# A change to a kernel

A Trainium2 kernel in raw Bass. Each change is traced through the code before it is run; then its result is given, and at the end why.

## The inputs

From the reference program:

~~~python
D_MODEL = 1024
BATCH = 1
SEQ = 512
DEPTH = 2
N_META = 16
BLOCK_Q = 128
MIX_WIDTH = D_MODEL // 2
V_HEAD_DIM = 64
MLA_HEADS = MIX_WIDTH // V_HEAD_DIM
QK_NOPE_DIM = 64
QK_ROPE_DIM = 32
QK_HEAD_DIM = QK_NOPE_DIM + QK_ROPE_DIM
Q_LORA_RANK = 3 * D_MODEL // 8
KV_LORA_RANK = D_MODEL // 4
ROPE_BASE = 10000.0
CONV_WIDTH = MIX_WIDTH
CONV_K = 3
S5_WIDTH = MIX_WIDTH
S5_GROUP = 16
S5_GROUPS = S5_WIDTH // S5_GROUP
S5_STATE = 64
N_BRANCH = 3
D_FF = 128 * ((8 * D_MODEL // 3 + 127) // 128)
ALPHA = (2.0 * DEPTH) ** 0.25
BETA = (8.0 * DEPTH) ** -0.25
LN_EPS = 1e-5
RMS_EPS = 1e-6
IN_SPLITS = (Q_LORA_RANK, KV_LORA_RANK, QK_ROPE_DIM, CONV_WIDTH, CONV_WIDTH, CONV_WIDTH, S5_WIDTH, N_BRANCH * D_MODEL)
D_IN = sum(IN_SPLITS)
kernel_name = "hybrid_mla_shortconv_s5_deepnorm_macaron"
~~~

The reference program's inputs, by name, type and shape:

~~~text
x: float32 [1, 512, 1024]
meta: float32 [16, 1024]
ffn1_w_gate: float32 [2, 1024, 2816]
ffn1_w_up: float32 [2, 1024, 2816]
ffn1_w_down: float32 [2, 2816, 1024]
ln1_g: float32 [2, 1024]
ln1_b: float32 [2, 1024]
w_in: float32 [2, 1024, 5792]
mla_q_norm_g: float32 [2, 384]
mla_w_uq: float32 [2, 384, 768]
mla_kv_norm_g: float32 [2, 256]
mla_w_ukv: float32 [2, 256, 1024]
mla_w_o: float32 [2, 512, 1024]
conv_w: float32 [2, 3, 512]
conv_b: float32 [2, 512]
conv_w_out: float32 [2, 512, 1024]
s5_a_re: float32 [2, 32, 64]
s5_a_im: float32 [2, 32, 64]
s5_log_dt: float32 [2, 32]
s5_b_re: float32 [2, 32, 64, 16]
s5_b_im: float32 [2, 32, 64, 16]
s5_c_re: float32 [2, 32, 16, 64]
s5_c_im: float32 [2, 32, 16, 64]
s5_d: float32 [2, 32, 16]
s5_w_glu: float32 [2, 512, 512]
s5_b_glu: float32 [2, 512]
s5_w_out: float32 [2, 512, 1024]
w_o: float32 [2, 1024, 1024]
ln2_g: float32 [2, 1024]
ln2_b: float32 [2, 1024]
ffn2_w_gate: float32 [2, 1024, 2816]
ffn2_w_up: float32 [2, 1024, 2816]
ffn2_w_down: float32 [2, 2816, 1024]
ln3_g: float32 [2, 1024]
ln3_b: float32 [2, 1024]
~~~

## The kernel

This version passes the check below. Parts that the changes do not touch are left out, as marked.

~~~python
import numpy as np
import concourse.bass as bass
from concourse import mybir
from contextlib import ExitStack
P = 128
D_MODEL, SEQ, DEPTH, N_META = 1024, 512, 2, 16
L = SEQ + N_META
HALF = L // 2
MIX = D_MODEL // 2
HEADS, NOPE, ROPE, VDIM = 8, 64, 32, 64
QKD = NOPE + ROPE
QR, KVR = 3 * D_MODEL // 8, D_MODEL // 4
CONV_K = 3
GROUP, GROUPS, STATE = 16, 32, 64
D_FF = P * ((8 * D_MODEL // 3 + P - 1) // P)
ALPHA = (2.0 * DEPTH) ** 0.25
LN_EPS, RMS_EPS = 1e-5, 1e-6
KD, NF, MT = D_MODEL // P, D_FF // P, MIX // P
TC = 8
NC = L // TC
CL_EARLY = 3
HC = NC // 2
PAIRS = GROUPS // 2
QT = [(i * P, min(P, L - i * P)) for i in range((L + P - 1) // P)]
NQ = len(QT)
VREG = (NQ - 1) * P
C_CKV = QR
C_KR = QR + KVR
C_XBAR = C_KR + ROPE
C_B = C_XBAR + MIX
C_C = C_B + MIX
C_U = C_C + MIX
C_G = C_U + MIX
KR_AT = 64
SLOTS = 4
RAW = 2
TURN_AT = 6
AHEAD = SLOTS - 1
DOWN_CUT = [(0, 6), (6, 6), (12, 5), (17, 5)]
FFN_CH = 2 * NF + 4 * KD
# ... lines 41 to 43 left out
B_CONV = B_M1 + N_M1
B_V = B_CONV + 3 * MT
B_GLU = B_V + 2
B_HEAD = B_GLU + MT
B_MERGE = B_HEAD + 2 * HEADS
B_WO = B_MERGE + 6 * KD
B_FFN2 = B_WO + KD
CH = B_FFN2 + FFN_CH
assert CH % SLOTS == 0 and not (B_M1 | B_HEAD | B_MERGE | B_WO | B_FFN2) % SLOTS
ARENA_WORDS = 53100
PC_LN = 0
PC_QG, PC_KG = 48, 51
PC_CW, PC_CB = 53, 65
PC_GB, PC_D = 69, 73
PC_N = 77
TWO_PI_INV = float(np.float32(1 / (2 * np.pi)))
PI_A = 6.28125
PI_B = float(np.float32(np.round((2 * np.pi - PI_A) * 2 ** 20) / 2 ** 20))
PI_C = float(np.float32(2 * np.pi - PI_A - PI_B))
ROUND = 12582912.0
SIN_MAX = 3.1415925
class Steps:
    def __init__(self, eng, sem, layer, per_layer):
        self.eng, self.sem, self.base, self.per_layer = eng, sem, layer * per_layer, per_layer
        self.n, self.it, self.size, self.start = 0, None, 0, 0
    def done(self, ins):
        ins.then_inc(self.sem, 1)
        self.n += 1
        self.wait()
    def wait(self):
        at = self.base + self.n
        if self.it is not None:
            at = at + self.it * self.size
        self.eng.wait_ge(self.sem, at)
    def enter(self, it, size):
        self.it, self.size, self.start = it, size, self.n
    def leave(self, times):
        assert self.n - self.start == self.size, (self.n, self.start, self.size)
        self.n = self.start + self.size * times
        self.it = None
    def close(self):
        assert self.n == self.per_layer, (self.n, self.per_layer)
def build(nc, t):
    f32, f32r = mybir.dt.float32, mybir.dt.float32r
    ALU, ACT, AX = mybir.AluOpType, mybir.ActivationFunctionType, mybir.AxisListType
    ds = bass.ds
    ctx = ExitStack()
    with ctx:
        UNIT = L * 4
        base = (nc.sbuf_base + 31) // 32 * 32
        ctx.enter_context(nc.sbuf_tensor("arena", [P, ARENA_WORDS], f32))
        top = [base]
        def at(name, shape, dt, offset):
            return nc.alloc_sbuf_tensor_at(name, shape, dt, offset=offset)
        def new(name, shape, dt=f32):
            n = 4
            for s in shape[1:]:
                n *= s
            off = top[0]
            top[0] += (n + 31) // 32 * 32
            return at(name, shape, dt, off), off
# ... lines 105 to 112 left out
        U = lambda k: m0 + k * UNIT
        stat, stat_off = new("stat", [P, 5, L])
# ... lines 115 to 154 left out
        X = at("s5_state", [P, 2, PAIRS, NC], f32, U(31))
        K = at("s5_toeplitz", [P, MT, TC, P], f32, U(19))
# ... lines 157 to 166 left out
        V = at("v", [P, NQ, HEADS * VDIM], f32, U(35))
        PT = at("probs_T", [P, NQ, L], f32, U(40))
        pr = at("probs", [P, 2, L], f32, U(45))
        qT = at("q", [P, 2, L], f32, U(47))
        kT = at("k", [P, 2, L], f32, U(49))
        vb = at("v_head", [P, 2, NQ, VDIM], f32, stat_off + 3 * UNIT)
        conv_u = at("conv_u", [P, L + 2], f32, stat_off + UNIT)
        mh = at("mix_hi", [P, KD, L], f32r, U(0))
        ml = at("mix_lo", [P, KD, L], f32r, U(36))
        mlf = at("mix_rest", [P, KD, L], f32, U(36))
        s5p = at("s5_params", [P, 12, PAIRS], f32, stat_off)
        tmp = at("s5_tmp", [P, 4, 512], f32, stat_off)
        ghf, yhf, ohf, mhf = (v.bitcast(f32) for v in (gh, yh, oh, mh))
        kvh3, kvl3 = (v[:, 0:2 * L].rearrange("p (k t) -> p k t", k=2) for v in (kvh, kvl))
        ps = ctx.enter_context(nc.psum_tensor("ps", [P, 8, 512], f32))
        pair = lambda k: ps[:, 2 * k:2 * k + 2, 0:HALF]
        two = lambda ap: ap.rearrange("p (h t) -> p h t", h=2)
        def sem(name):
            return ctx.enter_context(nc.semaphore(name))
        w_loaded = [sem(f"w_loaded{s}") for s in range(RAW)]
        w_rounded, w_split, chunk_done = sem("w_rounded"), sem("w_split"), sem("chunk_done")
        const_in, out_written, x_ready = sem("const_in"), sem("out_written"), sem("x_ready")
        tile_in = [sem(f"tile_in{k}") for k in range(KD)]
        par_in, s5p_in, b_in, c_in = sem("par_in"), sem("s5p_in"), sem("b_in"), sem("c_in")
        dve_step, act_step, passed = sem("dve_step"), sem("act_step"), sem("passed")
        silu_done, hid_done = sem("silu_done"), sem("hid_done")
        z_taken, ln_sums, ln_stat = sem("z_taken"), sem("ln_sums"), sem("ln_stat")
        ln_square, ln_mean_sq = sem("ln_square"), sem("ln_mean_sq")
        ln_var, ln_sd, ln_scaled, ln_hi = sem("ln_var"), sem("ln_sd"), sem("ln_scaled"), sem("ln_hi")
        dt_done, trig_in, trig_done, s5_half = sem("dt_done"), sem("trig_in"), sem("trig_done"), sem("s5_half")
        m1_taken, lf_ready, lf_turned, lf_taken, cl_ready, f_ready = (
            sem("m1_taken"), sem("lf_ready"), sem("lf_turned"), sem("lf_taken"), sem("cl_ready"), sem("f_ready"))
        u_stacked, rms_taken = sem("u_stacked"), sem("rms_taken")
        f_taken, scan_done, conv_taken, conv_hi, conv_done = (sem("f_taken"), sem("scan_done"), sem("conv_taken"),
                                                              sem("conv_hi_done"), sem("conv_done"))
        rms_sums, rms_stat, rms_sd, rms_scaled, rms_hi, lat_ready = (
            sem("rms_sums"), sem("rms_stat"), sem("rms_sd"), sem("rms_scaled"), sem("rms_hi"),
            sem("lat_ready"))
        k_zero, k_ready, k_taken, y_ready, y_taken, gelu_done, yh_done, y_split = (
            sem("k_zero"), sem("k_ready"), sem("k_taken"), sem("y_ready"), sem("y_taken"), sem("gelu_done"),
            sem("yh_done"), sem("y_split"))
        glu_sig, glu_out, glu_hi, glu_done = sem("glu_sig"), sem("glu_out"), sem("glu_hi"), sem("glu_done")
        kr_swap, kr_done, kr_set, v_taken = sem("kr_swap"), sem("kr_done"), sem("kr_set"), sem("v_taken")
        q_copied, k_copied, q_swap, q_ready, vb_done = (sem("q_copied"), sem("k_copied"), sem("q_swap"),
                                                        sem("q_ready"), sem("vb_done"))
        s_done, nb_ready, p_exp, p_ready, t_done, pt_done, pv_done, oh_done, o_done = (
            sem("s_done"), sem("nb_ready"), sem("p_exp"), sem("p_ready"), sem("t_done"), sem("pt_done"),
            sem("pv_done"), sem("oh_done"), sem("o_done"))
        gate_sig, merge_mul, mix_rest, mix_hi_done, mix_done = (sem("gate_sig"), sem("merge_mul"), sem("mix_rest_done"),
                                                                sem("mix_hi_done"), sem("mix_done"))
        ones_set, first_hi, swap_taken = sem("ones_set"), sem("first_hi"), sem("swap_taken")
        block = ctx.enter_context(nc.Block())
        def wait_apart(eng, s, value):
            eng.wait_ge(s, value)
            eng.sem_inc(passed, 1)
        def loop(eng, start, end):
            eng.sem_inc(passed, 1)
            return eng.Fori(start, end)
        def done_at(l, c):
            return l * CH + (c + 1 + SLOTS)
        @block.sync
        def _(sp):
            def load(l, c, it_chunks, ncols, src, k):
                wait_apart(sp, w_split, l * CH + it_chunks + (c + 1))
                dst = w_raw[:, c % RAW, 0:ncols].rearrange("p (k m) -> p k m", k=k)
                sp.dma_start(dst, src).then_inc(w_loaded[c % RAW], 16)
            def rows(w, l, r0, nk, c0, nm):
                return w[ds(l, 1), r0:r0 + nk * P, ds(c0, nm)].rearrange("a (k p) m -> p (a k) m", p=P)
            def ffn(l, b0, wg, wu, wd):
                with sp.Fori(0, NF // 2) as i:
                    for j in range(2):
                        for n, w in enumerate((wg, wu)):
                            load(l, b0 + 2 * j + n, i * 4, 8 * P, rows(w, l, 0, KD, (i * 2 + j) * P, P), KD)
                with sp.Fori(0, KD) as d:
                    for n, (r, nk) in enumerate(DOWN_CUT):
                        load(l, b0 + 2 * NF + n, d * 4, nk * P, rows(wd, l, r * P, nk, d * P, P), nk)
            sp.dma_start(z[:, 0], t["x_T"][0:P, :]).then_inc(tile_in[0], 16)
            with sp.Fori(0, DEPTH) as l:
# ... lines 245 to 262 left out
                with sp.Fori(0, KD // 2) as i:
                    for b in range(2):
                        for r, w in enumerate(("mla_w_o", "conv_w_out", "s5_w_out")):
                            n = 6 * b + 2 * r
                            load(l, B_MERGE + n, i * 12, 8 * P,
                                 rows(w_in, l, 0, KD, (i * 2 + b) * P + (C_G + r * D_MODEL), P), KD)
                            load(l, B_MERGE + n + 1, i * 12, MT * P, rows(t[w], l, 0, MT, (i * 2 + b) * P, P), MT)
                with sp.Fori(0, KD // 4) as i:
# ... lines 271 to 280 left out
        def _(pool):
            pool.sem_inc(w_split, RAW)
            with pool.Fori(0, DEPTH * CH // SLOTS) as i:
                for s in range(SLOTS):
                    pool.wait_ge(w_rounded, i * SLOTS + (s + 1))
                    pool.tensor_tensor(w_lo[:, s], w_raw[:, s % RAW], w_hi[:, s].bitcast(f32),
                                       ALU.subtract).then_inc(w_split, 1)
            pool.wait_ge(w_rounded, DEPTH * CH + 1)
            pool.tensor_tensor(w_lo[:, 0], w_raw[:, 0], w_hi[:, 0].bitcast(f32), ALU.subtract).then_inc(w_split, 1)
        @block.tensor
        def _(pe):
            pe.sem_inc(chunk_done, SLOTS)
            pe.sem_inc(t_done, 2)
            def split_ready(l, c, it_chunks=0):
                pe.wait_ge(w_split, l * CH + it_chunks + (c + 1 + RAW))
# ... lines 296 to 322 left out
            def sum_over_features(src, out, start=True, stop=True):
                for h in range(2):
                    ins = nc.tensor.matmul(out[:, h], ones[:], src[:, h * HALF:(h + 1) * HALF], start=start, stop=stop)
                return ins
            def layer_norm_middle(l, which):
                pe.wait_ge(ln_sums, (l * 3 + which) * 2 + 1)
                sum_over_features(stat[:, 1], pair(2)).then_inc(ln_stat, 1)
            def layer_norm_end(l, which):
                n = l * 3 + which
                pe.wait_ge(ln_sums, n * 2 + 2)
                sum_over_features(stat[:, 1], pair(2), stop=False)
                sum_over_features(stat[:, 2], pair(3), stop=False)
                pe.wait_ge(z_taken, n * KD + (KD + 2))
                sum_over_features(z[:, KD - 1], pair(2), start=False).then_inc(ln_stat, 1)
                pe.wait_ge(ln_square, n * 5 + 5)
                sum_over_features(stat[:, 4], pair(3), start=False).then_inc(ln_stat, 1)
            def ffn(l, b0, w):
                x0 = l * 24 + w * 16
                n0 = (l * 2 + w) * NF
                pe.wait_ge(silu_done, n0 + 2)
                pe.wait_ge(hid_done, n0 + 2)
                first_products(l, [pair(k) for k in range(3)], b0, xh, xl, x_ready, x0)
                split_ready(l, b0 + 3)
                product(pair(3), b0 + 3, 0, xh, xl, KD, True, True).then_inc(chunk_done, 1)
                with loop(pe, 1, NF // 2) as i:
                    n0 = (l * 2 + w) * NF + i * 2
                    for j in range(2):
                        c = b0 + 2 * j
                        split_ready(l, c, i * 4)
                        pe.wait_ge(silu_done, n0 + (j + 1))
                        product(pair(2 * j), c, 0, xh, xl, KD, True, True).then_inc(chunk_done, 1)
                        split_ready(l, c + 1, i * 4)
                        pe.wait_ge(hid_done, n0 + (j + 1))
                        product(pair(2 * j + 1), c + 1, 0, xh, xl, KD, True, True).then_inc(chunk_done, 1)
                pe.wait_ge(silu_done, (l * 2 + w) * NF + (NF + 1))
                for part in range(2):
                    with loop(pe, 0, 2) as i:
                        for b in range(2):
                            dd = part * 4 + b
                            pe.wait_ge(z_taken, (l * 3 + 2 * w) * KD + i * 2 + (dd + 1))
                            for n, (r, nk) in enumerate(DOWN_CUT):
                                c = b0 + 2 * NF + 4 * dd + n
                                split_ready(l, c, i * 8)
                                if part == 0 and b == 0 and r + nk > NF - 2:
                                    pe.wait_ge(hid_done, (l * 2 + w) * NF + (NF + 2))
                                product(pair(b), c, r, gh, gl, nk, n == 0, n == 3).then_inc(chunk_done, 1)
                    (layer_norm_middle, layer_norm_end)[part](l, 2 * w)
            def m1(l):
                pe.wait_ge(m1_taken, l * N_M1 + 3)
                first_products(l, [pair(k) for k in range(3)], B_M1, xh, xl, x_ready, l * 24 + 8)
                for n in range(3, N_M1):
                    c = B_M1 + n
                    if n == TURN_AT:
                        turn_inputs(l)
                    split_ready(l, c)
                    pe.wait_ge(m1_taken, l * N_M1 + (n + 1))
                    if n >= TURN_AT:
                        pe.wait_ge(lf_taken, l * 8 + 2 * (n - TURN_AT + 1))
                    product(pair(n % 4), c, 0, xh, xl, KD, True, True).then_inc(chunk_done, 1)
            def turn_inputs(l):
                pe.wait_ge(const_in, 16 * 5)
                pe.wait_ge(lf_ready, l + 1)
                for n in range(8):
                    bank = (2 * TURN_AT + n) % 8
                    if n % 2 == 0:
                        pe.wait_ge(m1_taken, l * N_M1 + (n // 2 + TURN_AT + 1))
                    for k in range(4):
                        ins = nc.tensor.transpose(ps[:, bank, k * P:(k + 1) * P],
                                                  lfS[:, n % 2, 4 * (n // 2) + k].rearrange("p h s -> p (h s)"),
                                                  ident[:])
                    ins.then_inc(lf_turned, 1)
            def latent_sums(l):
                for n in range(2):
                    pe.wait_ge(rms_sums, l * 2 + (n + 1))
                    pe.wait_ge(m1_taken, l * N_M1 + (N_M1 + 2 + n))
                    sum_over_features(stat[:, 3 + n], pair(2 + n)).then_inc(rms_stat, 1)
                wait_apart(pe, m1_taken, l * N_M1 + (N_M1 + 4))
                for h in range(2):
                    ins = nc.tensor.matmul(ps[64:96, 2 + h, 0:HALF], swap[64:96, :], kr[64:96, h * HALF:(h + 1) * HALF],
                                           start=True, stop=True)
                ins.then_inc(kr_swap, 1)
# ... lines 404 to 418 left out
            def conv(l):
                with loop(pe, 0, 3) as i:
                    for k in range(4):
                        split_ready(l, B_CONV + k, i * 4)
                        wait_apart(pe, f_taken, l * MT + (k + 1))
                        pe.wait_ge(conv_taken, l * 12 + i * 4 + (k + 1))
                        product(pair(k), B_CONV + k, 0, xh, xl, KD, True, True).then_inc(chunk_done, 1)
            def s5_toeplitz(l):
                pe.wait_ge(conv_taken, l * 12 + (12 + 4))
                pe.wait_ge(cl_ready, l + 1)
                for m in range(MT):
                    for q in range(4):
                        p = 4 * m + q
                        for ri in range(2):
                            ins = nc.tensor.matmul(ps[32 * q:32 * q + 32, m, 0:TC * 32],
                                                   bS[:, ri, p * 32:(p + 1) * 32],
                                                   cl[:, :, ri, p * 32:(p + 1) * 32],
                                                   start=ri == 0, stop=ri == 1)
                    ins.then_inc(k_ready, 1)
# ... lines 438 to 461 left out
            def glu(l):
                pe.wait_ge(y_split, l * MT + MT)
                for m in range(MT):
                    c = B_GLU + m
                    split_ready(l, c)
                    if m == 0:
                        pe.wait_ge(v_taken, l * NQ + NQ)
                    product(pair(m), c, 0, yh, yl, MT, True, True).then_inc(chunk_done, 1)
# ... lines 470 to 483 left out
                def make_q(i, b):
                    c = B_HEAD + 2 * b
                    split_ready(l, c, i * 4)
                    pe.wait_ge(o_done, l * HEADS + i * 2 + (b + 1))
                    product(pair(3), c, 0, cqh, cql, 3, True, True, m=QKD).then_inc(chunk_done, 1)
                def make_k(i, b):
                    c = B_HEAD + 2 * b + 1
                    split_ready(l, c, i * 4)
                    pe.wait_ge(swap_taken, l * HEADS + i * 2 + (b + 1))
                    product(pair(3), c, 0, kvh3, kvl3, 2, True, True).then_inc(chunk_done, 1)
                def swap_q(i, b):
                    wait_apart(pe, q_copied, l * HEADS + i * 2 + (b + 1))
                    for h in range(2):
                        ins = nc.tensor.matmul(ps[64:96, 6 + h, 0:HALF], swap[64:96, :],
                                               qT[64:96, b, h * HALF:(h + 1) * HALF], start=True, stop=True)
                    ins.then_inc(q_swap, 1)
# ... lines 500 to 583 left out
            def w_o(l):
                pe.wait_ge(merge_mul, l * 24 + (3 * KD + 1))
                first_products(l, [pair(0), pair(1)], B_WO, mh, ml, mix_done, l * KD)
                for part in range(2):
                    for b in range(2 * (1 - part), 4):
                        c = B_WO + part * 4 + b
                        split_ready(l, c)
                        pe.wait_ge(z_taken, (l * 3 + 1) * KD + (part * 4 + b + 1))
                        product(pair(b % 2), c, 0, mh, ml, KD, True, True).then_inc(chunk_done, 1)
                    (layer_norm_middle, layer_norm_end)[part](l, 1)
# ... lines 594 to 603 left out
                glu(l)
                heads(l)
                merge(l)
                w_o(l)
                ffn(l, B_FFN2, 1)
        @block.scalar
        def _(act):
            def ACTV(out, in_, f=ACT.Copy, **kw):
                return nc.scalar.activation(out, in_, f, **kw)
            def round_ahead(l, c, per4=0, i=None):
                c += AHEAD
                v, free = l * (CH // RAW) + (c // RAW + 1), l * CH + (c + 1)
                if i is not None:
                    v, free = v + i * (per4 * SLOTS // RAW), free + i * (per4 * SLOTS)
                act.wait_ge(chunk_done, free)
                act.wait_ge(w_loaded[c % RAW], v * 16)
                ACTV(w_hi[:, c % SLOTS], w_raw[:, c % RAW]).then_inc(w_rounded, 1)
            def square(l, which, k):
                n = l * 3 + which
                act.wait_ge(z_taken, n * KD + (k + 3))
                ACTV(stat[:, 3 + k % 2], z[:, k], ACT.Square).then_inc(ln_square, 1)
            def layer_norm_end(l, which, st):
                n = l * 3 + which
                st.done(ACTV(unused_root[:], eps_col[:], ACT.Sqrt))
                act.wait_ge(ln_stat, n * 3 + 2)
                ACTV(two(stat[:, 3]), pair(2), ACT.Square, scale=1.0 / D_MODEL).then_inc(ln_mean_sq, 1)
                act.wait_ge(ln_var, n + 1)
                ACTV(stat[:, 2], stat[:, 2], ACT.Sqrt, bias=eps_col[:, 0:1]).then_inc(ln_sd, 1)
                for k in range(KD):
                    act.wait_ge(ln_scaled, n * KD + (k + 1))
                    col = PC_LN + which * 16 + k
                    st.done(ACTV(z[:, k], z[:, k], ACT.Identity, scale=par[:, col:col + 1],
                                 bias=par[:, col + 8:col + 9]))
                    ACTV(xh[:, k], z[:, k]).then_inc(ln_hi, 1)
            def ffn(l, b0, w, st):
                with act.Fori(0, NF // 2) as i:
                    n0 = (l * 2 + w) * NF + i * 2
                    for j in range(2):
                        c = b0 + 2 * j
                        round_ahead(l, c, 1, i)
                        act.wait_ge(chunk_done, done_at(l, c) + i * 4)
                        act.wait_ge(hid_done, n0 + (j + 1))
                        ACTV(two(silu[:, j]), pair(2 * j), ACT.Silu).then_inc(silu_done, 1)
                        round_ahead(l, c + 1, 1, i)
                if w == 0:
                    act.wait_ge(s5p_in, l * 16 + 16)
                    ACTV(s5p[:, 2], s5p[:, 2], ACT.Exp).then_inc(dt_done, 1)
                    act.wait_ge(trig_in, l + 1)
                    ACTV(s5p[:, 3], s5p[:, 3], ACT.Exp)
                    ACTV(s5p[:, 6], s5p[:, 4], ACT.Sin)
                    ACTV(s5p[:, 7], s5p[:, 4], ACT.Sin, scale=0.5).then_inc(trig_done, 1)
                    act.wait_ge(par_in, l * 16 + 16)
                b1 = b0 + 2 * NF
                with act.Fori(0, KD // 2) as d:
                    for n in range(4):
                        round_ahead(l, b1 + n, 1, d)
                for k in range(KD // 2, KD):
                    for n in range(4):
                        round_ahead(l, b1 + 4 * k + n)
                        if n == 0:
                            square(l, 2 * w, k - 1)
                square(l, 2 * w, KD - 1)
                layer_norm_end(l, 2 * w, st)
# ... lines 667 to 677 left out
            with act.Fori(0, DEPTH) as l:
                st = Steps(act, act_step, l, ACT_STEPS)
                act.wait_ge(x_ready, l * 24 + 8)
                act.dma_start(par[:], t["par"][ds(l, 1)].rearrange("a p c -> (a p) c")).then_inc(par_in, 16)
# ... lines 682 to 686 left out
                for n in range(N_M1):
# ... lines 688 to 708 left out
                    elif n < MT + 3:
                        ACTV(two(cqf[:, n - MT]), src).then_inc(m1_taken, 1)
                    elif n < MT + 5:
                        ACTV(two(kvf[:, n - MT - 3]), src).then_inc(m1_taken, 1)
                    else:
                        ACTV(two(kr[64:96]), src[64:96]).then_inc(m1_taken, 1)
                act.wait_ge(rms_taken, l + 1)
                ACTV(stat[:, 3:5], stat[:, 3:5], ACT.Sqrt).then_inc(rms_sd, 1)
# ... lines 717 to 735 left out
                for m in range(MT):
                    round_ahead(l, B_GLU + m)
                    act.wait_ge(chunk_done, done_at(l, B_GLU + m))
                    if m >= 2:
                        act.wait_ge(glu_out, l * MT + (m - 1))
                    ACTV(two(stat[:, 2 + m % 2]), pair(m), ACT.Sigmoid,
                         bias=par[:, PC_GB + m:PC_GB + m + 1]).then_inc(glu_sig, 1)
                wait_apart(act, glu_done, l * MT + MT)
                def take_q(i, b):
                    c = B_HEAD + 2 * b
                    act.wait_ge(chunk_done, done_at(l, c) + i * 4)
                    ACTV(two(qT[0:QKD, b]), pair(3)[0:QKD]).then_inc(q_copied, 1)
                def take_k(i, b):
                    c = B_HEAD + 2 * b + 1
                    act.wait_ge(chunk_done, done_at(l, c) + i * 4)
                    ACTV(two(kT[0:NOPE, b]), pair(3)[0:NOPE]).then_inc(k_copied, 1)
                def take_v(i, b):
                    ACTV(vb[:, b], V[:, :, ds((i * 2 + b) * VDIM, VDIM)]).then_inc(vb_done, 1)
                def exps(i, b, j):
                    n, buf = (l * HEADS + i * 2 + b) * NQ + (j + 1), (NQ * b + j) % 2
                    q0, nq = QT[j]
                    act.wait_ge(nb_ready, n)
                    act.wait_ge(t_done, n)
                    col = NQ * b + j
                    src, dst = (ps[:, j, 0:q0 + P], pr[:, buf, 0:q0 + P]) if nq == P else (
                        pair(0)[0:nq], two(pr[0:nq, buf]))
                    ACTV(dst, src, ACT.Exp, scale=QKD ** -0.5, bias=small[0:nq, 1, col:col + 1],
                         accum_out=small[0:nq, 2, col:col + 1]).then_inc(p_exp, 1)
                def copy_t(i, b, j):
                    n, bank = (l * HEADS + i * 2 + b) * NQ + (j + 3), 4 + (NQ * b + j) % 2
                    q0, nq = QT[j]
                    act.wait_ge(t_done, n)
                    if nq == P:
                        ins = ACTV(PT[:, 0:j + 1, q0:q0 + P],
                                   ps[:, bank, 0:(j + 1) * P].rearrange("p (k q) -> p k q", q=P))
                    else:
                        ACTV(PT[:, 0:j, q0:q0 + nq], ps[:, bank, 0:j * nq].rearrange("p (k q) -> p k q", q=nq))
                        ins = ACTV(PT[0:nq, j, q0:q0 + nq], ps[0:nq, bank, j * nq:(j + 1) * nq])
                    ins.then_inc(pt_done, 1)
                def take_o(i, b):
                    wait_apart(act, pv_done, l * HEADS + i * 2 + (b + 1))
                    ACTV(oh[64 * b:64 * b + 64, ds(i, 1)].rearrange("p a (h t) -> p (a h) t", h=2),
                         pair(3)[64 * b:64 * b + 64]).then_inc(oh_done, 1)
# ... lines 779 to 814 left out
                with act.Fori(0, KD // 2) as i:
                    for n in range(6):
# ... lines 817 to 819 left out
                        act.wait_ge(merge_mul, l * 24 + i * 6 + (n + 1))
                        ACTV(two(stat[:, n % 2]), pair(2 * (n % 2)), ACT.Sigmoid).then_inc(gate_sig, 1)
                        round_ahead(l, c + 1, 3, i)
                for n in range(KD):
# ... lines 824 to 831 left out
        def _(dve):
            tt, ts, stt = nc.vector.tensor_tensor, nc.vector.tensor_scalar, nc.vector.scalar_tensor_tensor
            MUL, ADD, SUB = ALU.mult, ALU.add, ALU.subtract
            def follow(ins, s, value):
                ins.then_inc(s, 1)
                dve.wait_ge(s, value)
            def split_tile(st, hi, lo, rest, after=None):
                st.done(ts(hi, rest, 1.0, None, MUL))
                return tt(lo, rest, hi.bitcast(f32), SUB)
            def layer_norm(l, which, st, scale, last_chunk):
                n = l * 3 + which
                def take(k):
                    dve.wait_ge(chunk_done, done_at(l, last_chunk(k)))
                    ins = stt(two(z[:, k]), pair(k % 2), scale, two(z[:, k]), MUL, ADD)
                    follow(ins, z_taken, n * KD + (k + 3))
                for k in range(KD):
                    ins = tt(z[:, k], xhf[:, k], xlf[:, k], ADD)
                st.done(ins)
                take(0)
                take(1)
                st.done(tt(stat[:, 1], z[:, 0], z[:, 1], ADD))
                take(2)
                tt(stat[:, 1], stat[:, 1], z[:, 2], ADD).then_inc(ln_sums, 1)
                dve.wait_ge(ln_stat, n * 3 + 1)
                st.done(ts(two(stat[:, 0]), pair(2), 1.0 / (3 * P), None, MUL))
                st.done(tt(z[:, 3], z[:, 3], stat[:, 0], SUB))
                take(3)
                dev = lambda k: tt(z[:, k], z[:, k], stat[:, 0], SUB)
                square_of = lambda k, out: st.done(tt(out, z[:, k], z[:, k], MUL))
                add_sum = lambda k: tt(stat[:, 1], stat[:, 1], z[:, k], ADD)
                for k in (4, 0, 1, 2):
                    dev(k)
                st.done(stt(stat[:, 1], stat[:, 0], -3.0, stat[:, 1], MUL, ADD))
                add_sum(3)
                square_of(0, stat[:, 2])
                for k in range(3, KD - 1):
                    if k > 3:
                        take(k)
                        for j in {4: (5,), 5: (6, 7)}.get(k, ()):
                            dev(j)
                        add_sum(k)
                    dve.wait_ge(ln_square, n * 5 + (k - 2))
                    ins = tt(stat[:, 2], stat[:, 2], stat[:, 3 + k % 2], ADD)
                    if k < KD - 2:
                        st.done(ins)
                    if k in (4, 5):
                        square_of(k - 3, stat[:, 3 + (k + 1) % 2])
                        st.done(tt(stat[:, 2], stat[:, 2], stat[:, 3 + (k + 1) % 2], ADD))
                ins.then_inc(ln_sums, 1)
                take(KD - 1)
                dve.wait_ge(ln_stat, n * 3 + 3)
                dve.wait_ge(ln_mean_sq, n + 1)
                stt(two(stat[:, 2]), pair(3), 1.0 / D_MODEL, two(stat[:, 3]), MUL, SUB).then_inc(ln_var, 1)
                dve.wait_ge(ln_sd, n + 1)
                st.done(nc.vector.reciprocal(stat[:, 1], stat[:, 2]))
                tt(z[:, 0], z[:, 0], stat[:, 1], MUL)
                st.done(stt(two(stat[:, 3]), pair(2), 1.0 / D_MODEL, two(stat[:, 1]), MUL, MUL))
                for k in range(KD + 1):
                    if 0 < k < KD:
                        st.done(tt(z[:, k], z[:, k], stat[:, 1], MUL))
                    if k < KD:
                        tt(z[:, k], z[:, k], stat[:, 3], SUB).then_inc(ln_scaled, 1)
                    if k:
                        dve.wait_ge(ln_hi, n * KD + k)
                        tt(xl[:, k - 1], z[:, k - 1], xhf[:, k - 1], SUB).then_inc(x_ready, 1)
            def ffn(l, b0, w, st):
                with loop(dve, 0, NF // 2) as i:
                    st.enter(i, 4)
                    n0 = (l * 2 + w) * NF + i * 2
                    for j in range(2):
                        f = ds(i * 2 + j, 1)
                        flat = lambda ap: ap[:, f].rearrange("p a t -> p (a t)")
                        dve.wait_ge(silu_done, n0 + (j + 3))
                        dve.wait_ge(chunk_done, done_at(l, b0 + 2 * j + 1) + i * 4)
                        st.done(tt(glf[:, f].rearrange("p a (h t) -> p (a h) t", h=2), two(silu[:, j]),
                                   pair(2 * j + 1), MUL))
                        st.done(ts(flat(gh), flat(glf), 1.0, None, MUL))
                        tt(flat(gl), flat(glf), flat(ghf), SUB).then_inc(hid_done, 1)
                    st.leave(NF // 2)
                if w == 0:
                    s5_parameters(l, st)
                layer_norm(l, 2 * w, st, 0.5 / ALPHA, lambda k: b0 + 2 * NF + 4 * k + 3)
            def s5_parameters(l, st):
                q = lambda k: s5p[:, k]
                dve.wait_ge(dt_done, l + 1)
                tt(q(3), q(2), q(0), MUL)
                st.done(tt(q(4), q(2), q(1), MUL))
                st.done(ts(q(5), q(4), TWO_PI_INV, ROUND, MUL, ADD))
                st.done(ts(q(5), q(5), ROUND, None, SUB))
                for c in (PI_A, PI_B, PI_C):
                    st.done(stt(q(4), q(5), -c, q(4), MUL, ADD))
                ts(q(4), q(4), SIN_MAX, -SIN_MAX, ALU.min, ALU.max).then_inc(trig_in, 1)
                dve.wait_ge(trig_done, l + 1)
                st.done(tt(q(7), q(7), q(7), MUL))
                st.done(ts(q(7), q(7), -2.0, 1.0, MUL, ADD))
                tt(s5lam[:, 0], q(3), q(7), MUL)
                tt(s5lam[:, 1], q(3), q(6), MUL)
                mag, re, im = q(3), q(7), q(6)
                for k in range(3):
# ... lines 931 to 934 left out
                    tt(up, mag, mag, MUL)
                    tt(re, q(8), q(9), SUB)
                    st.done(ts(im, q(10), 2.0, None, MUL))
                    mag = up
                tt(q(8), re, re, MUL)
                st.done(tt(q(9), im, im, MUL))
                st.done(tt(q(8), q(8), q(9), ADD))
                st.done(ts(q(8), q(8), -0.5, 1.5, MUL, ADD))
                tt(re, re, q(8), MUL)
                st.done(tt(im, im, q(8), MUL))
# ... lines 945 to 947 left out
                nc.vector.reciprocal(q(5), q(5))
                st.done(ts(q(8), s5lam[:, 0], -1.0, None, ADD))
                tt(q(3), q(8), q(0), MUL)
                tt(q(4), s5lam[:, 1], q(1), MUL)
                tt(q(6), s5lam[:, 1], q(0), MUL)
                st.done(tt(q(7), q(8), q(1), MUL))
                tt(q(3), q(3), q(4), ADD)
                st.done(tt(q(6), q(6), q(7), SUB))
                tt(s5cf[:, 0], q(3), q(5), MUL)
                tt(s5cf[:, 1], q(6), q(5), MUL)
                st.done(ts(q(11), q(8), 1.0, None, MUL))
            def s5_tables(l, st):
                def cmul(out, ar, ai, br, bi, op_r, op_i, n):
                    p4 = [tmp[:, k, 0:PAIRS * n].rearrange("p (q h) -> p q h", q=PAIRS) for k in range(4)]
                    tt(p4[0], ar, br, MUL)
                    tt(p4[1], ai, bi, MUL)
                    tt(p4[2], ar, bi, MUL)
                    st.done(tt(p4[3], ai, br, MUL))
                    flat = len(out[0].shape) == 2
                    f = (lambda ap: ap.rearrange("p q h -> p (q h)")) if flat else (lambda ap: ap)
                    tt(out[0], f(p4[0]), f(p4[1]), op_r)
                    st.done(tt(out[1], f(p4[2]), f(p4[3]), op_i))
                def each(ap, n):
                    return ap.unsqueeze(2).to_broadcast([P, PAIRS, n])
# ... lines 972 to 975 left out
                cmul([bcomp[:, 0], bcomp[:, 1]], each(s5cf[:, 0], GROUP), each(s5cf[:, 1], GROUP), own(bcomp[:, 0]),
                     own(bcomp[:, 1]), SUB, ADD, GROUP)
                for j in range(TC):
                    br, bi = (own(bcomp[:, n]) if j == 0 else lfS[:, n, :, :, TC - j] for n in range(2))
                    cmul([lfS[:, n, :, :, TC - 1 - j] for n in range(2)], each(s5lam[:, 0], GROUP),
                         each(s5lam[:, 1], GROUP), br, bi, SUB, ADD, GROUP)
                dve.sem_inc(lf_ready, 1)
                cmul([bS[:, 0], bS[:, 1]], each(s5cf[:, 0], 32), each(s5cf[:, 1], 32), as_(braw[:, 0]),
                     as_(braw[:, 1]), SUB, ADD, 32)
                wr, wi = turns
                dve.memset(wr[:, :, 0:1], 1.0)
                dve.memset(wi[:, :, 0:1], 0.0)
                dve.memset(decays[:, :, 0:1], 0.0)
                ts(decays[:, :, 1:NC], decay[:].unsqueeze(2).to_broadcast([P, PAIRS, NC - 1]), 1.0, None, MUL)
                for n in range(2):
                    ins = ts(turns[n][:, :, 1], turn[:, n], 1.0, None, MUL)
                st.done(ins)
                k = 1
                while k < NC - 1:
                    w = min(k, NC - 1 - k)
                    wk = [v[:, :, k:k + 1].to_broadcast([P, PAIRS, w]) for v in turns]
                    cmul([v[:, :, k + 1:k + 1 + w] for v in turns], wk[0], wk[1], wr[:, :, 1:1 + w],
                         wi[:, :, 1:1 + w], SUB, ADD, w)
                    k += w
                dve.wait_ge(c_in, l * 16 + 16)
                dve.wait_ge(lf_turned, l * 8 + 8)
                ts(cl[:, 0, 0], craw[:, 0], 1.0, None, MUL)
                st.done(ts(cl[:, 0, 1], craw[:, 1], -1.0, None, MUL))
                for j in range(1, CL_EARLY):
                    cl_step(j, [tmp[:, k] for k in range(4)], st)
            def cl_step(j, tmps, st):
                as_ = lambda ap: ap.rearrange("p (q h) -> p q h", q=PAIRS)
                lr, li = (s5lam[:, n].unsqueeze(2).to_broadcast([P, PAIRS, 32]) for n in range(2))
                br, bi = (as_(cl[:, j - 1, n]) for n in range(2))
                for dst, a, b in zip(tmps, (lr, li, lr, li), (br, bi, bi, br)):
                    ins = tt(as_(dst), a, b, MUL)
                st.done(ins)
                tt(cl[:, j, 0], tmps[0], tmps[1], ADD)
                st.done(tt(cl[:, j, 1], tmps[2], tmps[3], SUB))
            def conv_tile(l, m, st):
                n0 = 3 * m
                def there(n):
                    dve.wait_ge(chunk_done, done_at(l, B_CONV + n0 + n))
                    return pair((n0 + n) % 4)
                def taken(ins, n):
                    follow(ins, conv_taken, l * 12 + (n0 + n + 5))
                taken(ts(two(stat[:, 0]), there(0), 1.0, None, MUL), 0)
                taken(tt(two(conv_u[:, 2:]), two(stat[:, 0]), there(1), MUL), 1)
                tap = lambda j: par[:, PC_CW + 4 * j + m:PC_CW + 4 * j + m + 1]
                st.done(ts(stat[:, 0], conv_u[:, 2:], tap(2), par[:, PC_CB + m:PC_CB + m + 1], MUL, ADD))
                for j in (1, 0):
                    st.done(stt(stat[:, 0], conv_u[:, j:j + L], tap(j), stat[:, 0], MUL, ADD))
                taken(tt(two(zlf[:, m]), two(stat[:, 0]), there(2), MUL), 2)
                split_tile(st, zh[:, m], zl[:, m], zlf[:, m]).then_inc(conv_done, 1)
            def scan(l, st):
                st.done(dve.memset(X[:, :, :, 0:1].rearrange("p r q c -> p (r q) c"), 0.0))
                N = NC - 1
# ... lines 1033 to 1083 left out
            def latents_begin(l, st):
                for v in (kvh, kvl):
                    dve.memset(v[:, 2 * L:2 * L + P].bitcast(f32), 0.0)
                dve.wait_ge(rms_sd, l + 1)
                for n in range(2):
                    ins = nc.vector.reciprocal(stat[:, 3 + n], stat[:, 3 + n])
                st.done(ins)
            def latent_tiles(l, n, st):
                src, hi, lo, k1, col = ((cqf, cqh, cql, 3, PC_QG), (kvf, kvh3, kvl3, 2, PC_KG))[n]
                for k in range(k1):
                    g = par[:, col + k:col + k + 1]
                    st.done(tt(src[:, k], src[:, k], stat[:, 3 + n], MUL))
                    st.done(ts(hi[:, k], src[:, k], g, None, MUL))
                    stt(lo[:, k], src[:, k], g, hi[:, k].bitcast(f32), MUL, SUB).then_inc(lat_ready, 1)
            def s5_outputs(l, st):
                for m in range(MT):
                    dve.wait_ge(y_ready, l * MT + (m + 1))
                    half = lambda ap: ap.rearrange("p (h s) c -> p h s c", h=2)
                    stt(half(ug[:, :, m]), half(ug[:, :, m]), par[:, PC_D + m:PC_D + m + 1],
                        ps[:, 2 * (m % 2):2 * (m % 2) + 2, 0:HALF].rearrange("p h (s c) -> p h s c", s=TC // 2),
                        MUL, ADD).then_inc(y_taken, 1)
                tok = lambda ap: ap.rearrange("p (c s) -> p c s", s=TC)
                for m in range(MT):
                    dve.wait_ge(gelu_done, l * MT + (m + 1))
                    gelu = ug[:, :, m].rearrange("p s c -> p c s")
                    st.done(ts(tok(yh[:, m]), gelu, 1.0, None, MUL))
                    tt(tok(yl[:, m]), gelu, tok(yhf[:, m]), SUB).then_inc(y_split, 1)
                for m in range(MT):
                    dve.wait_ge(glu_sig, l * MT + (m + 1))
# ... lines 1113 to 1115 left out
            def heads(l, st):
                scale = QKD ** -0.5
                at_head = lambda i, b: l * HEADS + i * 2 + b
                def rope_q(i, b):
                    dve.wait_ge(q_swap, at_head(i, b) + 1)
                    tt(two(stat[64:96, 1 + b]), ps[64:96, 6:8, 0:HALF], two(rope_sin[64:96]),
                       MUL).then_inc(swap_taken, 1)
                    st.done(tt(qT[64:96, b], qT[64:96, b], rope_cos[64:96], MUL))
                    tt(qT[64:96, b], qT[64:96, b], stat[64:96, 1 + b], ADD).then_inc(q_ready, 1)
                def row_max(i, b, j):
                    q0, nq = QT[j]
                    col = NQ * b + j
                    dve.wait_ge(s_done, at_head(i, b) * NQ + (j + 1))
                    if nq == P:
                        diag, row, ax = ps[:, j, q0:q0 + P], ps[:, j, 0:q0 + P], AX.X
                    else:
                        diag, row, ax = ps[0:nq, 1, q0 - HALF:L - HALF], pair(0)[0:nq], AX.XY
                    st.done(tt(diag, diag, mask[0:nq, 0:nq], ADD))
                    st.done(nc.vector.tensor_reduce(small[0:nq, 0, col:col + 1], row, ax, ALU.max))
                    ts(small[0:nq, 1, col:col + 1], small[0:nq, 0, col:col + 1], -scale, None,
                       MUL).then_inc(nb_ready, 1)
                def normalise(i, b, j):
                    q0, nq = QT[j]
                    col, buf = NQ * b + j, (NQ * b + j) % 2
                    dve.wait_ge(p_exp, at_head(i, b) * NQ + (j + 1))
                    st.done(nc.vector.reciprocal(small[0:nq, 3, col:col + 1], small[0:nq, 2, col:col + 1]))
                    n = q0 + nq
                    ts(pr[0:nq, buf, 0:n], pr[0:nq, buf, 0:n], small[0:nq, 3, col:col + 1], None,
                       MUL).then_inc(p_ready, 1)
                def take_o(i, b):
                    dve.wait_ge(oh_done, at_head(i, b) + 1)
                    rows = slice(64 * b, 64 * b + 64)
                    view = lambda ap: ap[rows, ds(i, 1)].rearrange("p a (h t) -> p (a h) t", h=2)
                    tt(view(ol), pair(3)[rows], view(ohf), SUB).then_inc(o_done, 1)
                def begin(i, b):
                    row_max(i, b, 0)
                    row_max(i, b, 1)
                    normalise(i, b, 0)
                    row_max(i, b, 2)
                    normalise(i, b, 1)
                    row_max(i, b, 3)
                def head(i, b, i_next, last=False):
                    normalise(i, b, 2)
                    row_max(i, b, 4)
                    normalise(i, b, 3)
                    if not last:
                        rope_q(i_next, 1 - b)
                    normalise(i, b, 4)
                    if not last:
                        begin(i_next, 1 - b)
                    take_o(i, b)
# ... lines 1167 to 1175 left out
            def merge(l, st):
                with loop(dve, 0, KD // 2) as i:
                    st.enter(i, 6)
                    for b in range(2):
                        k = ds(i * 2 + b, 1)
                        flat = lambda ap: ap[:, k].rearrange("p a t -> p (a t)")
                        for r in range(3):
                            n = 3 * b + r
                            dve.wait_ge(gate_sig, l * 24 + i * 6 + (n + 3))
                            dve.wait_ge(chunk_done, done_at(l, B_MERGE + 2 * n + 1) + i * 12)
                            dst = mlf[:, k].rearrange("p a (h t) -> p (a h) t", h=2) if r == 0 else two(stat[:, 2])
                            ins = tt(dst, two(stat[:, n % 2]), pair(2 * (n % 2) + 1), MUL)
                            follow(ins, merge_mul, l * 24 + i * 6 + (n + 3))
                            if r:
                                st.done(tt(flat(mlf), flat(mlf), stat[:, 2], ADD))
                        st.done(ts(flat(mh), flat(mlf), 1.0, None, MUL))
                        tt(flat(ml), flat(mlf), flat(mhf), SUB).then_inc(mix_done, 1)
                    st.leave(KD // 2)
            dve.sem_inc(hid_done, 2)
# ... lines 1195 to 1200 left out
            for k in range(KD):
                dve.wait_ge(tile_in[k], 16)
                ts(xh[:, k], z[:, k], 1.0, None, MUL).then_inc(first_hi, 1)
                dve.wait_ge(first_hi, k + 1)
                tt(xl[:, k], z[:, k], xhf[:, k], SUB).then_inc(x_ready, 1)
            dve.wait_ge(const_in, 16 * 5)
            with loop(dve, 0, DEPTH) as l:
                st = Steps(dve, dve_step, l, DVE_STEPS)
                ffn(l, B_FFN1, 0, st)
                s5_tables(l, st)
                latent_sums(l, st)
                scan(l, st)
                st.done(dve.memset(conv_u[:, 0:2], 0.0))
                late_tmp = [cl_tmp[k // 2][:, k % 2] for k in range(4)]
                for m in range(3):
                    conv_tile(l, m, st)
                    for j in range(CL_EARLY + 2 * m, min(TC, CL_EARLY + 2 * m + 2)):
                        cl_step(j, late_tmp, st)
                dve.sem_inc(cl_ready, 1)
                conv_tile(l, 3, st)
                latents_begin(l, st)
                latent_tiles(l, 0, st)
                latent_tiles(l, 1, st)
                s5_outputs(l, st)
                heads(l, st)
                merge(l, st)
                layer_norm(l, 1, st, 1.0 / ALPHA, lambda k: B_WO + k)
                ffn(l, B_FFN2, 1, st)
                st.close()
ACT_STEPS, DVE_STEPS = 27, 436
_WEIGHTS = ("ffn1_w_gate", "ffn1_w_up", "ffn1_w_down", "w_in", "mla_w_uq", "mla_w_ukv", "mla_w_o", "conv_w_out",
            "s5_w_glu", "s5_w_out", "w_o", "ffn2_w_gate", "ffn2_w_up", "ffn2_w_down")
def _layout(inp):
    a = {n: np.ascontiguousarray(inp[n]) for n in _WEIGHTS}
    a["x_T"] = np.ascontiguousarray(np.concatenate([inp["meta"], inp["x"][0]], 0).T)
    tiles = lambda v: v.reshape(DEPTH, -1, P).transpose(0, 2, 1)
    cols = []
    for n in ("ln1", "ln2", "ln3"):
        cols += [tiles(inp[n + "_g"]), tiles(inp[n + "_b"])]
    cols += [tiles(inp["mla_q_norm_g"]), tiles(inp["mla_kv_norm_g"])]
    cols += [tiles(inp["conv_w"][:, j]) for j in range(CONV_K)] + [tiles(inp["conv_b"])]
    cols += [tiles(inp["s5_b_glu"]), tiles(inp["s5_d"].reshape(DEPTH, MIX))]
    a["par"] = np.ascontiguousarray(np.concatenate(cols, 2))
    def states(v):
        return v.reshape(DEPTH, PAIRS, 2, STATE).transpose(0, 2, 3, 1).reshape(DEPTH, P, PAIRS)
    log_dt = np.broadcast_to(inp["s5_log_dt"][:, :, None], (DEPTH, GROUPS, STATE))
    a["s5_par"] = np.ascontiguousarray(np.stack([states(v) for v in
                                                 (inp["s5_a_re"], inp["s5_a_im"], log_dt)], 2))
    def b_states(v):
        v = v.reshape(DEPTH, PAIRS, 2, STATE, GROUP)
        out = np.zeros((DEPTH, 2, STATE, PAIRS, 2, GROUP), v.dtype)
        for g in range(2):
            out[:, g, :, :, g] = v[:, :, g].transpose(0, 2, 1, 3)
        return out.reshape(DEPTH, P, PAIRS * 2 * GROUP)
    def b_own(v):
        return v.reshape(DEPTH, PAIRS, 2, STATE, GROUP).transpose(0, 2, 3, 1, 4).reshape(DEPTH, P, PAIRS * GROUP)
    for name, lay in (("s5_b", b_states), ("s5_b_own", b_own)):
        a[name] = np.ascontiguousarray(np.stack([lay(inp["s5_b_re"]), lay(inp["s5_b_im"])], 2))
    a["s5_c"] = np.ascontiguousarray(np.stack([b_states(inp[n].transpose(0, 1, 3, 2))
                                               for n in ("s5_c_re", "s5_c_im")], 2))
    a["c_ident"] = np.eye(P, dtype=np.float32)
    a["c_mask"] = np.triu(np.full((P, P), -1e30, np.float32), 1)
    inv_freq = np.float32(10000.0) ** (-np.arange(0, ROPE, 2, dtype=np.float32) / np.float32(ROPE))
    ang = inv_freq[:, None].astype(np.float32) * np.arange(L, dtype=np.float32)[None, :]
    a["c_cos"] = np.concatenate([np.cos(ang)] * 2, 0).astype(np.float32)
    a["c_sin"] = np.concatenate([-np.sin(ang), np.sin(ang)], 0).astype(np.float32)
    a["c_swap"] = np.roll(np.eye(ROPE, dtype=np.float32), ROPE // 2, 1)
    return a
def kernel(**inputs):
    import concourse.bacc as bacc
    from concourse.bass_utils import run_bass_kernel_spmd
    nc = bacc.Bacc("TRN2", target_bir_lowering=False, num_devices=1)
    arrays = _layout(inputs)
    t = {n: nc.dram_tensor(f"in_{n}", a.shape, mybir.dt.from_np(a.dtype), kind="ExternalInput").ap()
         for n, a in arrays.items()}
    t["out"] = nc.dram_tensor("out_T", (D_MODEL, SEQ), mybir.dt.float32, kind="ExternalOutput").ap()
    build(nc, t)
    r = run_bass_kernel_spmd(nc, [{f"in_{n}": a for n, a in arrays.items()}], core_ids=[0])
    return np.ascontiguousarray(r.results[0]["out_T"].T)[None]
~~~

## The check

Each version is built for the chip and then run in the instruction-level simulator with its race detector on. The run must end, and the outputs must be finite and agree with the reference within bounds. A version can fail by a data race, a semaphore race, a deadlock, NaN or inf, wrong values, a read of memory that it has not written, or a refusal by the build. The simulator fills memory that was never written with NaN and refuses most reads of bytes that still belong to an earlier tile. The race detector takes semaphore waits and drains, with what follows from them, as order. Queue order serves between TensorE's matmuls and transposes, except in the row-tile case below; on another engine it does not order a compute instruction's write after an earlier compute instruction's read, whatever the distance. It also counts as data races, when nothing orders them, two engines on one PSUM bank and 32-partition quadrant, reads included; two matmuls from different row tiles of one tiling mode into one bank and quadrant; and two Pool instructions in which different Q7 cores both read or both write the same 16 partitions, the cores being counted from each operand's start partition. A wait on an engine's compute instruction covers its earlier compute instructions. Most reads of SBUF or PSUM bytes last written under another tensor's name are refused, padding included.

## Change 1, to the kernel above

~~~diff
--- before.py
+++ after.py
@@ -879,21 +879,23 @@
                         st.done(tt(stat[:, 2], stat[:, 2], stat[:, 3 + (k + 1) % 2], ADD))
                 ins.then_inc(ln_sums, 1)
                 take(KD - 1)
+                dve.wait_ge(ln_stat, n * 3 + 2)
+                st.done(ts(two(stat[:, 0]), pair(2), 1.0 / D_MODEL, None, MUL))
                 dve.wait_ge(ln_stat, n * 3 + 3)
                 dve.wait_ge(ln_mean_sq, n + 1)
                 stt(two(stat[:, 2]), pair(3), 1.0 / D_MODEL, two(stat[:, 3]), MUL, SUB).then_inc(ln_var, 1)
+                for k in range(2):
+                    dev(k)
                 dve.wait_ge(ln_sd, n + 1)
                 st.done(nc.vector.reciprocal(stat[:, 1], stat[:, 2]))
-                tt(z[:, 0], z[:, 0], stat[:, 1], MUL)
-                st.done(stt(two(stat[:, 3]), pair(2), 1.0 / D_MODEL, two(stat[:, 1]), MUL, MUL))
                 for k in range(KD + 1):
-                    if 0 < k < KD:
-                        st.done(tt(z[:, k], z[:, k], stat[:, 1], MUL))
                     if k < KD:
-                        tt(z[:, k], z[:, k], stat[:, 3], SUB).then_inc(ln_scaled, 1)
+                        tt(z[:, k], z[:, k], stat[:, 1], MUL).then_inc(ln_scaled, 1)
                     if k:
                         dve.wait_ge(ln_hi, n * KD + k)
                         tt(xl[:, k - 1], z[:, k - 1], xhf[:, k - 1], SUB).then_inc(x_ready, 1)
+                    if k + 2 < KD:
+                        st.done(dev(k + 2))
             def ffn(l, b0, w, st):
                 with loop(dve, 0, NF // 2) as i:
                     st.enter(i, 4)
@@ -1227,7 +1229,7 @@
                 layer_norm(l, 1, st, 1.0 / ALPHA, lambda k: B_WO + k)
                 ffn(l, B_FFN2, 1, st)
                 st.close()
-ACT_STEPS, DVE_STEPS = 27, 436
+ACT_STEPS, DVE_STEPS = 27, 433
 _WEIGHTS = ("ffn1_w_gate", "ffn1_w_up", "ffn1_w_down", "w_in", "mla_w_uq", "mla_w_ukv", "mla_w_o", "conv_w_out",
             "s5_w_glu", "s5_w_out", "w_o", "ffn2_w_gate", "ffn2_w_up", "ffn2_w_down")
 def _layout(inp):
~~~

### Trace

1. The diff, in order.
 - Hunk 1a adds, after `take(KD - 1)`, a wait `ln_stat >= n*3+2` and a stepped `ts` from `pair(2)` (PSUM banks 4 and 5) to `stat[:, 0]`.
 - Hunk 1b adds `dev(0)` and `dev(1)` between the `ln_var` instruction and the `ln_sd` wait; they read `stat[:, 0]` and update `z[:, 0]`, `z[:, 1]`.
 - Hunk 1c removes the first `z[:, 0]` multiply and the stepped `stt` that read `pair(2)` and wrote `stat[:, 3]`.
 - Hunk 1d replaces, in the final loop, the stepped multiply and the subtract by one multiply that increments `ln_scaled`, and adds a stepped `dev(k + 2)` for k = 0..5.
 - Hunk 2 sets `DVE_STEPS` from 436 to 433.

2. Step counts. Before, the tail held one step for the reciprocal, one for the `stt` and seven for k = 1..7, which is 9. Now it holds one for the `ts`, one for the reciprocal and six for k = 0..5, which is 8. `layer_norm` runs three times per layer (which = 0, 1, 2), so 436 - 3 = 433. `st.close()` agrees. The calls lie outside any `st.enter` region, since `ffn` leaves its loop before `layer_norm`, so no loop size changes.

3. Arithmetic. The early part subtracts an estimate of the mean from each z tile. `pair(2)` at the end holds the sum of the shifted z over all features: `layer_norm_end` on TensorE adds `stat[:, 1]` and then `z[:, KD - 1]`. Dividing by 1024 gives the remaining mean m. Before, the result was z*r - m*r; now it is (z - m)*r. These are equal up to rounding. The variance still uses `pair(3)`/1024 minus the square in `stat[:, 3]`, whose inputs the added instructions do not change. Values hold.

4. Can `dev(k)` change a z tile that another engine still reads? The ScalarE squares read `z[:, 3]` to `z[:, 7]`. The fifth increments `ln_square` to n*5+5, TensorE waits for that before its last sum, and that sum gives `ln_stat` n*3+3, for which VectorE waits before `ln_var`. The TensorE read of `z[:, 7]` precedes the same last increment in TensorE order. All the added `dev` calls come after that wait, so those reads are finished. Closed by `dve.wait_ge(ln_stat, n * 3 + 3)`.

5. The final loop's own hazards on VectorE, where the Trainium skill says a same-engine read after write needs a semaphore. `dev(0)` and `dev(1)` carry no increment, but the stepped reciprocal after them is waited for, and this covers earlier VectorE instructions.
 - k = 0: multiply `z[:, 0]`, then `dev(2)`, stepped.
 - k = 1: multiply `z[:, 1]`, wait `ln_hi >= n*8+1`, write `xl[:, 0]`, then `dev(3)`, stepped.
 - k = 2: multiply `z[:, 2]`, whose `dev` was waited for at k = 0.
 - k = 5: multiply `z[:, 5]`, then `dev(7)`, stepped.
 - k = 6 and 7: no `dev`; `z[:, 6]` was prepared at k = 4 and `z[:, 7]` at k = 5.
 - k = 8: only `xl[:, 7]`.
 Every multiply finds its tile ready.

6. The ScalarE side of the loop waits for `ln_scaled >= n*8+(k+1)` and updates `z[:, k]`. The multiply that writes z is itself the one that carries the increment. VectorE reads `z[:, k-1]` only after `ln_hi` reaches n*8+k. `dev(k + 2)` touches a tile two ahead, for which ScalarE has no permission yet. There are still eight increments of `ln_scaled`. No cycle arises: `ln_scaled` for k = 0 depends only on the reciprocal.

7. `stat[:, 0]` and the semaphores. The old contents of `stat[:, 0]` are read by earlier VectorE `dev` calls and by the stepped `stt` with -3.0. The last `dev` (tiles 6 and 7 at k = 5) is followed by stepped instructions in the same trip, so the write is ordered after those reads. No printed TensorE or ScalarE line of the norm reads `stat[:, 0]`. The new wait `ln_stat >= n*3+2` has TensorE as its only incrementer, after a first value of n*3+1 already waited for; the value is met by one increment. Reads of `stat[:, 0]` by `dev` follow the stepped `ts`. The `ts` operands are legal: fp32 PSUM in, SBUF out, on VectorE.

8. Who else touches banks 4 and 5 when the new `ts` reads them? TensorE has completed its sums into `pair(2)` when `ln_stat` reaches n*3+2, and then writes `pair(3)`, banks 6 and 7, so it does not collide. ScalarE is different. Its `layer_norm_end` has:
 `act.wait_ge(ln_stat, n * 3 + 2)`
 `ACTV(two(stat[:, 3]), pair(2), ACT.Square, scale=1.0 / D_MODEL).then_inc(ln_mean_sq, 1)`.
 This also reads all 128 partitions of banks 4 and 5, released by the very same value.

9. Does anything order these two reads? From ScalarE to VectorE the link is `ln_mean_sq`, but VectorE waits for `ln_mean_sq >= n + 1` only after the new `ts` and its step. From VectorE to ScalarE, the last thing before the square is `z_taken` n*8+10 from `take(7)`, used by `square(l, which, KD - 1)`, and that precedes the `ts`. The next one is `ln_var`, for which ScalarE waits only after the square. For n = 0: both engines wait for `ln_stat >= 2`, then VectorE reads banks 4 and 5 and ScalarE reads banks 4 and 5, with neither waiting for the other. The same holds for n = 1 to 5. The removed `stt` read `pair(2)` after the waits on `ln_mean_sq` and `ln_sd`, which ordered it behind the ScalarE read; moving the read earlier lost that order.

10. Is a pair of reads a fault? The Trainium skill's PSUM page states that two engines on one bank and quadrant at once raise `PSUM_COLLISION`, ScalarE read with VectorE read included, and that colliding reads return wrong data. The check counts this as a data race, reads included. The suspicion stands.

11. Weighing. Step counts, values, tile hazards, `ln_scaled` and the new semaphore value all close. The one fault is the unordered VectorE and ScalarE reads of banks 4 and 5, present on every layer norm, first at n = 0, and independent of the omitted lines. The forecast is a data race through a PSUM bank conflict.

Verdict before the run: it fails with a data race (chance of passing: 4 in 100).

### Result

The version failed with a data race.

~~~text
PsumBankConflict: PSUM bank conflict (core 0): Activation READ(ps) and the earlier DVE READ(ps) both use PSUM bank 4, partitions 0-31, and nothing orders them: the earlier instruction is DVE instruction #176 and engine Activation is only synchronized with DVE instructions through #175.
Prior Instruction I-8260 : DVE TensorScalarPtr wait:S[ln_stat]>=R[DVE_tmp_8257] out=[dt.float32@stat_55_set:[[2640, 128], [1, 528]]] in=[dt.float32@ps_set+2048:[[4096, 128], [512, 2], [1, 264]], 0.0009765625] op0=AluOpType.mult reverse0=False op1=AluOpType.bypass reverse1=False apply_transpose=False is_tensor_scalar_addr=False is_scalar_tensor_tensor=False is_tensor_tensor_scan=False negate_second_output=False  update:S[dve_step]++1
Current Instruction I-6447 : ACT Activation wait:S[ln_stat]>=R[Activation_tmp_6444] out=[dt.float32@stat_55_set+1584:[[2640, 128], [1, 528]]] in=[dt.float32@ps_set+2048:[[4096, 128], [512, 2], [1, 264]], 0, 0.0009765625, 0] func=ActivationFunctionType.Square  update:S[ln_mean_sq]++1
~~~

## Trying a fix

Step 9 found this fault. DVE #176 is the new `ts`; the current ACT instruction is the `ln_mean_sq` square. Both read bank 4 after `ln_stat`, and ACT knows DVE only through #175, `take(KD - 1)`. DVE's `ln_mean_sq` wait must precede the `ts`.

~~~diff
--- before.py
+++ after.py
@@ -881,7 +881,7 @@
                 take(KD - 1)
                 dve.wait_ge(ln_stat, n * 3 + 2)
+                dve.wait_ge(ln_mean_sq, n + 1)
                 st.done(ts(two(stat[:, 0]), pair(2), 1.0 / D_MODEL, None, MUL))
                 dve.wait_ge(ln_stat, n * 3 + 3)
-                dve.wait_ge(ln_mean_sq, n + 1)
                 stt(two(stat[:, 2]), pair(3), 1.0 / D_MODEL, two(stat[:, 3]), MUL, SUB).then_inc(ln_var, 1)
                 for k in range(2):
~~~

The VectorE read of banks 4 and 5 now follows the completed ScalarE square. That square needs only `ln_stat` at n*3+2 and earlier work, nothing from the new `ts`, so no cycle forms. The step count stays 433, and `ln_var` still follows both waits. The remaining risk is a second fault that this one hid, in the reordered z updates or behind a left-out line; the printed order shows none. Chance of passing: 93 in 100.

The patched version passed the check.

The run confirms that the moved wait closes the conflict and that 433 steps fit; the patched version was not run on a chip. The patch cures the fault. It gives up the overlap of the two reads of `pair(2)`, which the bank rule forbids; the shift by `dev` and the single multiply remain. `dve.wait_ge(ln_stat, n * 3 + 2)` is now implied by the `ln_mean_sq` wait. `layer_norm` is the one printed place that the patch mends.

## Why change 1 failed

The deciding rule is in the check's text and in the PSUM page of the Trainium skill: two engines may not be on one bank and quadrant at once, reads included. By that page an overlap on a chip raises `PSUM_COLLISION` (status 1004) and mostly returns wrong data, so the fault is one that a chip can meet too; neither version was run on one. Before the change, `dve.wait_ge(ln_mean_sq, n + 1)` stood ahead of VectorE's last read of `pair(2)`.

The trace in hindsight. Steps 8 and 9 decided it, and the runs bear them out.

Step 11 is false in "independent of the omitted lines": the definition of ScalarE's `layer_norm_end` is printed, but its call for which = 1 (n = 1 and 4) is not, nor are ScalarE's calls of `ffn`. Step 9's "The same holds for n = 1 to 5" rests on those lines too; the message shows one pair only.

The recount of 9 steps before and 8 after, hence 436 - 3 = 433, holds. No second fault showed. The patched version keeps the printed `dev` and multiply order, so the doubts closed in steps 3 to 7 are settled for the simulator.

To carry over. When a PSUM read is moved earlier on one engine, list every other engine's access to the same bank and quadrants, and check that waits still order each one before or after it; two reads collide as well.
